# A change to a kernel

A Trainium2 kernel in Tile for eight cores. Each change is traced through the code before it is run; then its result is given, and at the end why.

## The reference

~~~python
import math
import jax, jax.numpy as jnp
from jax import lax
import numpy as np
D_MODEL = 2048
BATCH = 1
SEQ = 512
DEPTH = 1
HEAD_DIM = 64
A_Q_HEADS = 16
A_KV_HEADS = 4
A_GROUP = A_Q_HEADS // A_KV_HEADS
WINDOW = 128
B_HEADS = 16
BLOCK = 128
D_FF = ((8 * D_MODEL // 3 + 255) // 256) * 256
EPS = 1e-6
A_Q_W = A_Q_HEADS * HEAD_DIM
A_KV_W = A_KV_HEADS * HEAD_DIM
B_W = B_HEADS * HEAD_DIM
IN_SPLITS = (A_Q_W, A_KV_W, A_KV_W, B_W, B_W, B_W, D_MODEL, D_MODEL)
IN_WIDTH = sum(IN_SPLITS)
IN_OFFSETS = tuple(int(o) for o in np.cumsum(IN_SPLITS)[:-1])
kernel_name = "hybrid_swa_sink_stickbreaking_gated"
def rmsnorm(x, g):
    xf = x.astype(jnp.float32)
    inv = lax.rsqrt(jnp.mean(xf * xf, axis=-1, keepdims=True) + EPS)
    return (xf * inv * g.astype(jnp.float32)).astype(x.dtype)
def alibi_slopes(n_heads):
    h = jnp.arange(1, n_heads + 1, dtype=jnp.float32)
    return jnp.exp2(-8.0 * h / n_heads)
def sliding_window_attention(q, k, v, sinks):
    B, S = q.shape[0], q.shape[1]
    nb = S // BLOCK
    qb = q.reshape(B, nb, BLOCK, A_KV_HEADS, A_GROUP, HEAD_DIM)
    kb = k.reshape(B, nb, BLOCK, A_KV_HEADS, HEAD_DIM)
    vb = v.reshape(B, nb, BLOCK, A_KV_HEADS, HEAD_DIM)
    pad_k = jnp.zeros_like(kb[:, :1])
    pad_v = jnp.zeros_like(vb[:, :1])
    kk = jnp.concatenate([jnp.concatenate([pad_k, kb[:, :-1]], axis=1), kb], axis=2)
    vv = jnp.concatenate([jnp.concatenate([pad_v, vb[:, :-1]], axis=1), vb], axis=2)
    scale = 1.0 / math.sqrt(HEAD_DIM)
    s = jnp.einsum('bnqhgd,bnkhd->bnhgqk', qb, kk).astype(jnp.float32) * scale
    qi = jnp.arange(BLOCK)[:, None]
    ki = jnp.arange(2 * BLOCK)[None, :]
    dist = (BLOCK + qi - ki)
    blk = jnp.arange(nb)[:, None, None]
    valid = (dist >= 0) & (dist < WINDOW)
    valid = valid[None] & ((blk > 0) | (ki[None] >= BLOCK))
    slopes = alibi_slopes(A_Q_HEADS).reshape(A_KV_HEADS, A_GROUP)
    s = s - slopes[:, :, None, None] * dist.astype(jnp.float32)[None, None]
    s = jnp.where(valid[None, :, None, None], s, -jnp.inf)
    sink = sinks.astype(jnp.float32).reshape(A_KV_HEADS, A_GROUP)[None, None, :, :, None, None]
    sink = jnp.broadcast_to(sink, s.shape[:-1] + (1,))
    p = jax.nn.softmax(jnp.concatenate([s, sink], axis=-1), axis=-1)[..., :-1]
    o = jnp.einsum('bnhgqk,bnkhd->bnqhgd', p.astype(v.dtype), vv)
    return o.reshape(B, S, A_Q_W)
def stick_breaking_attention(q, k, v):
    B, S = q.shape[0], q.shape[1]
    nb = S // BLOCK
    scale = 1.0 / math.sqrt(HEAD_DIM)
    qb = q.reshape(B, nb, BLOCK, B_HEADS, HEAD_DIM).transpose(1, 0, 2, 3, 4)
    kpos = jnp.arange(S)
    def one_block(args):
        qblk, i = args
        z = jnp.einsum('bqhd,bkhd->bhqk', qblk, k).astype(jnp.float32) * scale
        tpos = i * BLOCK + jnp.arange(BLOCK)
        causal = kpos[None, :] < tpos[:, None]
        log_beta = jax.nn.log_sigmoid(z)
        log_fail = jnp.where(causal, jax.nn.log_sigmoid(-z), 0.0)
        suffix = lax.cumsum(log_fail, axis=3, reverse=True) - log_fail
        a = jnp.where(causal, jnp.exp(log_beta + suffix), 0.0)
        return jnp.einsum('bhqk,bkhd->bqhd', a.astype(v.dtype), v)
    o = lax.map(one_block, (qb, jnp.arange(nb)))
    return o.transpose(1, 0, 2, 3, 4).reshape(B, S, B_W)
def swiglu(h, w_in, w_down):
    gu = h @ w_in
    gate, up = jnp.split(gu, 2, axis=-1)
    return (jax.nn.silu(gate) * up) @ w_down
def setup_float32(seed: int = 0) -> dict:
    key = jax.random.key(0)
    ks = jax.random.split(key, 12)
    f32 = jnp.float32
    def w(k, shape, fan_in):
        return jax.random.normal(k, shape, f32) * (fan_in ** -0.5)
    def gain(k, shape):
        return 1.0 + 0.02 * jax.random.normal(k, shape, f32)
    return {
        "x": jax.random.normal(ks[0], (BATCH, SEQ, D_MODEL), f32),
        "norm_mix_g": gain(ks[1], (DEPTH, D_MODEL)),
        "w_in": w(ks[2], (DEPTH, D_MODEL, IN_WIDTH), D_MODEL),
        "sink_logits": 0.5 * jax.random.normal(ks[3], (DEPTH, A_Q_HEADS), f32),
        "w_branch_a": w(ks[4], (DEPTH, A_Q_W, D_MODEL), A_Q_W),
        "w_branch_b": w(ks[5], (DEPTH, B_W, D_MODEL), B_W),
        "w_out": w(ks[6], (DEPTH, D_MODEL, D_MODEL), D_MODEL),
        "norm_ffn_g": gain(ks[7], (DEPTH, D_MODEL)),
        "w_ffn_in": w(ks[8], (DEPTH, D_MODEL, 2 * D_FF), D_MODEL),
        "w_ffn_down": w(ks[9], (DEPTH, D_FF, D_MODEL), D_FF),
        "norm_final_g": gain(ks[10], (D_MODEL,)),
    }
def reference_float32(x, norm_mix_g, w_in, sink_logits, w_branch_a, w_branch_b, w_out,
              norm_ffn_g, w_ffn_in, w_ffn_down, norm_final_g):
    B, S, _ = x.shape
    for layer in range(DEPTH):
        h = rmsnorm(x, norm_mix_g[layer])
        proj = h @ w_in[layer]
        qa, ka, va, qb, kb, vb, ga, gb = jnp.split(proj, IN_OFFSETS, axis=-1)
        ya = sliding_window_attention(
            qa.reshape(B, S, A_Q_HEADS, HEAD_DIM),
            ka.reshape(B, S, A_KV_HEADS, HEAD_DIM),
            va.reshape(B, S, A_KV_HEADS, HEAD_DIM),
            sink_logits[layer]) @ w_branch_a[layer]
        yb = stick_breaking_attention(
            qb.reshape(B, S, B_HEADS, HEAD_DIM),
            kb.reshape(B, S, B_HEADS, HEAD_DIM),
            vb.reshape(B, S, B_HEADS, HEAD_DIM)) @ w_branch_b[layer]
        merged = jax.nn.sigmoid(ga) * ya + jax.nn.sigmoid(gb) * yb
        x = x + merged @ w_out[layer]
        x = x + swiglu(rmsnorm(x, norm_ffn_g[layer]), w_ffn_in[layer], w_ffn_down[layer])
    return rmsnorm(x, norm_final_g)
_drawn_inputs = setup_float32
def setup_float32(seed=0):
    import zlib
    import numpy as np
    out = dict(_drawn_inputs(seed))
    spreads = {}
    factors = {'norm_mix_g': 5.139, 'sink_logits': 16.011, 'norm_ffn_g': 4.046, 'norm_final_g': 8.205}
    for name, (base, spread) in spreads.items():
        noise = np.random.default_rng([zlib.crc32(name.encode()), seed]).standard_normal(out[name].shape)
        drawn = base * np.exp(spread * noise) if base else spread * noise
        out[name] = __import__('jax').numpy.asarray(drawn.astype(out[name].dtype))
    for name, factor in factors.items():
        out[name] = (out[name] * factor).astype(out[name].dtype)
    return out
def setup_inputs():
    return {k: jnp.asarray(v).astype(jnp.bfloat16) for k, v in setup_float32(0).items()}
def reference(**inputs):
    out = reference_float32(**{k: v.astype(jnp.float32) for k, v in inputs.items()})
    return jax.tree.map(lambda v: v.astype(jnp.bfloat16), out)
~~~

## The kernel

This version passes the check below.

~~~python
import numpy as np
from concourse import bass, mybir
BF = mybir.dt.bfloat16
F16 = mybir.dt.float16
F32 = mybir.dt.float32
ACTF = mybir.ActivationFunctionType
ALU = mybir.AluOpType
AX = mybir.AxisListType
PSUM = bass.MemoryType.PSUM
EIGHT = ("core_a", "core_b", "hbm")
D = 2048
KT = 16
S = 512
CH = 256
NEG = -1.0e30
EPS = 1e-6
def input_shard_spec():
    return {
        "x": (None, None, EIGHT),
        "norm_mix_g": (None, EIGHT),
        "sink_logits": (None, EIGHT),
        "w_branch_a": (None, None, EIGHT),
        "w_branch_b": (None, None, EIGHT),
        "w_out": (None, None, EIGHT),
        "norm_ffn_g": (None, EIGHT),
        "w_ffn_down": (None, None, EIGHT),
        "norm_final_g": (EIGHT,),
    }
def _bias_table():
    q = np.arange(128)[:, None]
    k = np.arange(256)[None, :]
    dist = 128 + q - k
    valid = (dist >= 0) & (dist < 128)
    tab = np.empty((8, 128, 2, 256), np.float32)
    for c in range(8):
        for h in range(2):
            slope = 2.0 ** (-8.0 * (2 * c + h + 1) / 16)
            tab[c, :, h, :] = np.where(valid, -slope * dist, NEG)
    return tab.reshape(8 * 128, 512)
def kernel(tc, ins, outs):
    nc = tc.nc
    out = outs[0]
    G = [list(range(8))]
    import contextlib
    es = contextlib.ExitStack()
    with es:
        P = lambda name, **kw: es.enter_context(tc.tile_pool(name=name, **kw))
        cst = P("cst", bufs=1)
        wts = P("wts", bufs=1)
        big = P("big", bufs=1)
        reg = P("reg", bufs=1)
        mgp = P("mgp", bufs=1)
        wk = P("wk", bufs=2)
        ps_mm = P("ps_mm", bufs=2, space=PSUM)
        ps_z = P("ps_z", bufs=4, space=PSUM)
        ps_pt = P("ps_pt", bufs=1, space=PSUM)
        ps_o = P("ps_o", bufs=1, space=PSUM)
        es.enter_context(tc.manual_schedule())
        def ld(dst, src):
            nc.sync.dma_start(out=dst, in_=src)
        xown = cst.tile([128, 4, 256], BF, name="xown")
        xr = ins["x"][0].rearrange("(t p) c -> p t c", p=128)
        for i in range(2):
            ld(xown[:, 2 * i:2 * i + 2, :], xr[:, 2 * i:2 * i + 2, :])
        gmb = cst.tile([128, 2], BF, name="gmb")
        nc.scalar.dma_start(out=gmb[:], in_=ins["norm_mix_g"][0].rearrange("(t p) -> p t", p=128))
        apid = nc.scalar.partition_id()
        ahalf = apid // 2
        pid = nc.sync.partition_id()
        half_pid = pid // 2
        nc.scalar.preload_act_table_set("natural_log_exp_and_others")
        identb = cst.tile([128, 128], BF, name="identb")
        nc.gpsimd.memset(identb[:], 0.0)
        nc.gpsimd.affine_select(
            out=identb[:], in_=identb[:], compare_op=ALU.not_equal, fill=1.0, base=0,
            pattern=[[-1, 128]], channel_multiplier=1,
        )
        ones = cst.tile([128, 128], BF, name="ones")
        nc.vector.memset(ones[:], 1.0)
        nones = cst.tile([128, 128], F16, name="nones")
        nc.vector.memset(nones[:], -1.0)
        mhalf = cst.tile([128, 4], F32, name="mhalf")
        nc.vector.memset(mhalf[:], -0.5)
        qp = {b: cst.tile([128, 2, S], F16, name=f"qp{b}") for b in "AB"}
        vA = cst.tile([128, 4, 256], BF, name="vA")
        vB = cst.tile([128, 4, 256], BF, name="vB")
        w_in = ins["w_in"][0]
        def wcols(c0, n):
            return w_in[:, bass.ds(c0, n)].rearrange("(k p) c -> p k c", p=128)
        wq = {}
        for nm, o, n in (("qB", 0, 128), ("kB", 4096, 128), ("v", 8192, 192), ("qA", 14336, 128)):
            wq[nm] = reg.tile([128, KT, n], BF, name="w" + nm, offset=o)
        wg = [reg.tile([128, KT, 256], BF, name=f"wg{b}", offset=22528 + 8192 * b) for b in range(2)]
        def ghalf(pid_, t):
            return w_in[:, bass.ds(pid_ * 256 + 4608, 256)].rearrange("(r t p) c -> t p r c", t=2, p=128)[t]
        nc.scalar.dma_start(out=wg[0][:, 0:KT:2, :], in_=ghalf(apid, 0))
        def warm(n):
            wm = ps_o.tile([128, 512], F32, name="o")
            for _ in range(n):
                nc.tensor.matmul(
                    wm[:], lhsT=ones[:], rhs=ones[:].unsqueeze(1).broadcast_to([128, 4, 128]), start=True, stop=True
                )
        XS = 2.0 ** -6
        gms = cst.tile([128, 2], F32, name="gms")
        nc.vector.tensor_scalar_mul(gms[:], gmb[:], XS)
        hm = cst.tile([128, 2, S], F16, name="hm")
        hT = [reg.tile([128, 8, S], F16, name=f"hT{t}", offset=38912 + 8192 * t) for t in range(2)]
        ssx = cst.tile([128, 4], F32, name="ssx")
        ssxa = cst.tile([128, 8, 4], F32, name="ssxa")
        warm(4)
        for c in range(2):
            for t in range(2):
                tp = ps_z.tile([128, CH], BF, name="z")
                for o in range(2):
                    nc.tensor.transpose(
                        tp[:, o * 128:(o + 1) * 128], xown[:, 2 * c + o, t * 128:(t + 1) * 128], identb[:]
                    )
                if t == 0:
                    nc.vector.tensor_scalar_mul(hm[:, 0, c * CH:(c + 1) * CH], tp[:], gms[:, 0:1])
                else:
                    nc.scalar.activation(hm[:, 1, c * CH:(c + 1) * CH], tp[:], ACTF.Copy, scale=gms[:, 1:2])
        warm(8)
        junk = wts.tile([128, 4, 256], BF, name="jx", offset=16384)
        for i in range(4):
            if i < 2:
                nc.scalar.activation(junk[:, i, :], xown[:, i, :], ACTF.Square, accum_out=ssx[:, i:i + 1])
            else:
                nc.vector.scalar_tensor_tensor(
                    out=junk[:, i, :], in0=xown[:, i, :], scalar=1.0, in1=xown[:, i, :],
                    op0=ALU.mult, op1=ALU.mult, accum_out=ssx[:, i:i + 1],
                )
        def bcast(dst, src, pat):
            sm = sems.pop(0)
            inc = cc.remote_dma_broadcast_einops(dst, src, remote_sem=sm, repeat=pat)
            cc.wait_inc(sm, inc, acquire=[dst])
        def hold(tile_):
            nc.gpsimd.memset(tile_, 0.0)
        hTs = {(t, c): hT[t][:, :, c * CH:(c + 1) * CH] for t in range(2) for c in range(2)}
        shared = [*hTs.values(), ssxa[:]]
        with tc.collective(replica_groups=G, shared_outs=shared, sems=5) as cc:
            sems = list(cc.sems)
            for t, c in hTs:
                bcast(hTs[t, c], hm[:, t, c * CH:(c + 1) * CH], "R p f -> S p R f")
                if (t, c) == (0, 0):
                    hold(wg[0][:, 1, 0:2])
            bcast(ssxa[:], ssx[:], "R p f -> S p R f")
        ntri = cst.tile([128, 128], F16, name="ntri")
        nc.gpsimd.affine_select(
            out=ntri[:], in_=nones[:], compare_op=ALU.is_ge, fill=0.0, base=0,
            pattern=[[-1, 128]], channel_multiplier=1,
        )
        maskB = cst.tile([128, 128], BF, name="maskB")
        nc.gpsimd.memset(maskB[:], 0.0)
        nc.gpsimd.affine_select(
            out=maskB[:], in_=maskB[:], compare_op=ALU.is_gt, fill=NEG, base=0,
            pattern=[[1, 128]], channel_multiplier=-1,
        )
        for t in (qp["B"], vB, qp["A"], vA):
            nc.vector.memset(t[:], 0.0)
        ident16 = cst.tile([128, 128], F16, name="ident16")
        nc.vector.tensor_copy(ident16[:], identb[:])
        ld(wg[0][:, 1:KT:2, :], ghalf(pid, 1))
        ld(wq["qA"][:], wcols(pid * 128, 128))
        ld(wq["v"][:, :, 0:64], wcols((pid % 2) * 256 + half_pid * 64 + 1024, 64))
        ld(wq["v"][:, :, 64:192], wcols(pid * 128 + 3584, 128))
        ld(wq["qB"][:], wcols(pid * 128 + 1536, 128))
        ld(wq["kB"][:], wcols(pid * 128 + 2560, 128))
        bias = cst.tile([128, 2, 256], F32, name="bias")
        btab = nc.inline_tensor(_bias_table(), name="btab")
        ld(bias[:], btab[bass.ds(pid * 128, 128), :].rearrange("p (h k) -> p h k", h=2))
        sink = cst.tile([128, 2], BF, name="sink")
        ld(sink[:], ins["sink_logits"][0].partition_broadcast(128))
        gff = cst.tile([128, 2], BF, name="gff")
        ld(gff[:], ins["norm_ffn_g"][0].rearrange("(t p) -> p t", p=128))
        gfin = cst.tile([128, 256], BF, name="gfin")
        ld(gfin[:], ins["norm_final_g"][:].partition_broadcast(128))
        negsink = cst.tile([128, 2, 2], F32, name="negsink")
        sinkf = cst.tile([128, 2, 2], F32, name="sinkf")
        gfff = cst.tile([128, 2], F32, name="gfff")
        inv4 = cst.tile([128, 4], F32, name="inv4")
        epsx = cst.tile([128, 1], F32, name="epsx")
        nc.vector.memset(epsx[:], EPS * XS * XS)
        invx = cst.tile([128, S], F32, name="invx")
        def rms_x():
            ms = wk.tile([128, 4], F32, name="ms")
            nc.vector.tensor_reduce(out=ms[:], in_=ssxa[:].rearrange("p r o -> p o r"), axis=AX.X, op=ALU.add)
            nc.scalar.activation(inv4[:], ms[:], ACTF.Ln, scale=XS * XS / D, bias=epsx[:])
            nc.scalar.activation(inv4[:], inv4[:], ACTF.Exp, scale=-0.5)
            inv_split(inv4, invhl)
        invhl = cst.tile([128, 2, 4], BF, name="invhl")
        def inv_split(inv, hl):
            nc.vector.tensor_copy(hl[:, 0], inv[:])
            nc.vector.tensor_tensor(out=hl[:, 1], in0=inv[:], in1=hl[:, 0], op=ALU.subtract)
        def inv_spread(hl, ib):
            for o in range(hl.shape[2]):
                for m in range(2):
                    nc.tensor.matmul(
                        ib[:, o * 128:(o + 1) * 128], lhsT=hl[:, m, o:o + 1].broadcast_to([128, 128]), rhs=identb[:],
                        start=m == 0, stop=m == 1,
                    )
        def rms_spread():
            ib = ps_z.tile([128, S], F32, name="z")
            inv_spread(invhl, ib)
            nc.scalar.copy(invx[:], ib[:])
        kT = {b: cst.tile([128, S], F16, name=f"kT{b}") for b in "AB"}
        KS = [(t, r) for t in range(2) for r in range(8)]
        def mm_kb(acc, w, col, lo, hi):
            for n in range(lo, hi):
                t, r = KS[n]
                nc.tensor.matmul(
                    acc[:], lhsT=w[:, 2 * r + t, col:col + 128], rhs=hT[t][:, r, :], start=n == 0, stop=n == KT - 1
                )
                yield 0.262
        def q_evac(b, acc):
            for h in range(2):
                nc.vector.scalar_tensor_tensor(
                    out=qp[b][64 * h:64 * h + 64, h, :], in0=acc[64 * h:64 * h + 64], scalar=0.125,
                    in1=invx[64 * h:64 * h + 64], op0=ALU.mult, op1=ALU.mult,
                )
        def run(it):
            for _ in it:
                pass
        OTm = {(b, c): cst.tile([128, CH], BF, name=f"OTm{b}{c}") for b in "AB" for c in range(2)}
        OT = {}
        for i, (b, c) in enumerate(OTm):
            OT[b, c] = big.tile([128, 8, CH], BF, name=f"OT{b}{c}", offset=i * 4096)
        sg = [cst.tile([128, 4, CH], F16, name=f"sg{c}") for c in range(2)]
        def filler():
            for t in range(2):
                acc = ps_mm.tile([128, S], F32, name="mm")
                yield from mm_kb(acc, wg[1], t * 128, 0, 16)
                g_evac(1, t, acc)
        kvm = cst.tile([128, 4, 64], F16, name="kvm")
        kvall = big.tile([128, 8, 4, 64], F16, name="kvall", offset=0)
        kdup = cst.tile([128, 4, 128], F16, name="kdup")
        def project_v():
            for i0 in range(2):
                va = ps_mm.tile([128, 2, 192], F32, name="mm")
                for o in range(2):
                    i = 2 * i0 + o
                    for n, (t, r) in enumerate(KS):
                        nc.tensor.matmul(
                            va[:, o, :], lhsT=hT[t][:, r, i * 128:(i + 1) * 128], rhs=wq["v"][:, 2 * r + t, :],
                            start=n == 0, stop=n == KT - 1,
                        )
                for o in range(2):
                    i = 2 * i0 + o
                    nc.scalar.activation(kvm[:, i, :], va[:, o, 0:64], ACTF.Copy, scale=inv4[:, i:i + 1])
                for o in range(2):
                    i = 2 * i0 + o
                    nc.vector.tensor_scalar_mul(
                        vB[:, i, :].rearrange("p (a z) -> p a z", z=64)[:, 0:4:3, :],
                        va[:, o, 64:192].rearrange("p (a z) -> p a z", a=2), inv4[:, i:i + 1],
                    )
        def k_pick():
            for d in range(2):
                nc.scalar.copy(
                    kdup[:, :, 64 * d:64 * d + 64], kvall[:, bass.ds(ahalf * 2, 1), :, :].rearrange("p o i z -> p (o i) z")
                )
        def v_pick():
            for d in range(2):
                nc.scalar.copy(
                    vA[:, :, 192 * d:192 * d + 64],
                    kvall[:, bass.ds(ahalf * 2 + 1, 1), :, :].rearrange("p o i z -> p (o i) z"),
                )
        def kA_tr():
            tp = ps_pt.tile([128, 4, 128], F16, name="pt")
            for i in range(4):
                nc.tensor.transpose(tp[:, i, :], kdup[:, i, :], ident16[:])
            nc.scalar.copy(kT["A"][:], tp[:].rearrange("p i t -> p (i t)"))
        def g_evac(b, t, acc):
            for c in range(2):
                nc.vector.tensor_tensor(
                    out=sg[c][:, 2 * b + t, :], in0=acc[:, c * CH:(c + 1) * CH], in1=invx[:, c * CH:(c + 1) * CH],
                    op=ALU.mult,
                )
        FL = filler()
        spent = [0.0]
        def fill(us):
            end = spent[0] + us
            while spent[0] < end:
                v = next(FL, None)
                if v is None:
                    return
                spent[0] += v
        accg = [ps_mm.tile([128, S], F32, name="mm") for _ in range(2)]
        def mm_quarter(m, t, c):
            for r in range(8):
                nc.tensor.matmul(
                    accg[m][:, c * CH:(c + 1) * CH], lhsT=wg[0][:, 2 * r + t, m * 128:(m + 1) * 128],
                    rhs=hTs[t, c][:, r, :], start=t == 0 and c == 0 and r == 0, stop=t == 1 and c == 1 and r == 7,
                )
        for c in range(2):
            for m in range(2):
                mm_quarter(m, 0, c)
        for m in range(2):
            mm_quarter(m, 1, 0)
        rms_x()
        for m in range(2):
            mm_quarter(m, 1, 1)
        rms_spread()
        for m in range(2):
            g_evac(0, m, accg[m])
        acc = ps_mm.tile([128, S], F32, name="mm")
        run(mm_kb(acc, wq["qA"], 0, 0, 16))
        q_evac("A", acc)
        project_v()
        with tc.collective(replica_groups=G, shared_outs=[kvall[:]], sems=1, stream="kv") as cc:
            sems = list(cc.sems)
            bcast(kvall[:], kvm[:], "R p i z -> S p R i z")
            hold(wg[1][:, 0, 0:2])
        ld(wg[1][:], wcols(pid * 256 + 6656, 256))
        wbr = [reg.tile([128, 8, 256], BF, name=f"wbr{b}", offset=55296 + 4096 * b) for b in range(2)]
        ld(wbr[0][:], ins["w_branch_a"][0].rearrange("(k p) c -> p k c", p=128))
        ld(wbr[1][:], ins["w_branch_b"][0].rearrange("(k p) c -> p k c", p=128))
        wo = reg.tile([128, KT, 256], BF, name="wo", offset=63488)
        ld(wo[:], ins["w_out"][0].rearrange("(k p) c -> p k c", p=128))
        wfa = wts.tile([128, KT, 2, 256], BF, name="wfa", offset=0)
        wfb = wts.tile([128, KT, 896], BF, name="wfb", offset=16384)
        w_ff = ins["w_ffn_in"][0]
        def fcols(c0, n):
            return w_ff[:, bass.ds(c0, n)].rearrange("(k p) c -> p k c", p=128)
        for g in range(2):
            ld(wfa[:, :, g, :], fcols(pid * 704 + 5632 * g, 256))
        nc.vector.tensor_scalar_mul(negsink[:], sink[:].unsqueeze(1).broadcast_to([128, 2, 2]), -1.0)
        nc.vector.tensor_copy(sinkf[:], sink[:].unsqueeze(1).broadcast_to([128, 2, 2]))
        GR = [[3, 2], [1], [0]]
        units = [(h, g) for g in range(3) for h in range(2)]
        zt, segs_of, sp_of, a_of = {}, {}, {}, {}
        for u in units:
            segs, w = [], 0
            for kb in GR[u[1]]:
                segs.append((kb, w))
                w += S - 128 * kb
            segs_of[u] = (segs, w)
        Lt = {}
        def b_z(u):
            h, g = u
            segs, w = segs_of[u]
            z = ps_z.tile([128, S], F32, name="z")
            zt[u] = z
            for kb, o in segs:
                nc.tensor.matmul(
                    z[:, o:o + S - 128 * kb], lhsT=kT["B"][:, kb * 128:(kb + 1) * 128], rhs=qp["B"][:, h, kb * 128:S],
                    start=o == 0, stop=False,
                )
                nc.tensor.matmul(
                    z[:, o:o + 128], lhsT=identb[:], rhs=maskB[:], start=False, stop=kb == segs[-1][0]
                )
            L = big.tile([128, S], F32, name=f"L{units.index(u) % 4}", offset=8192 + 2048 * (units.index(u) % 4))
            Lt[u] = L
            nc.vector.tensor_scalar_min(L[:, 0:w], z[:, 0:w], 30.0)
        def b_log(*us):
            for u in us:
                L, w = Lt[u], segs_of[u][1]
                nc.scalar.activation(L[:, 0:w], L[:, 0:w], ACTF.Exp)
            for u in us:
                L, w = Lt[u], segs_of[u][1]
                nc.scalar.activation(L[:, 0:w], L[:, 0:w], ACTF.Ln, bias=1.0)
        def b_sp(u):
            h, g = u
            segs, w = segs_of[u]
            sp = mgp.tile([128, S], F16, name=f"sp{h}{g}", offset=1024 * (3 * h + g))
            nc.vector.tensor_tensor(out=sp[:, 0:w], in0=zt[u][:, 0:w], in1=Lt[u][:, 0:w], op=ALU.max)
            for kb, o in segs:
                sp_of[h, kb] = (sp, o)
        def b_back(u):
            h, g = u
            segs, w = segs_of[u]
            z = zt[u]
            for kb, o in segs:
                sp, so = sp_of[h, kb]
                n = S - 128 * kb
                later = [k2 for k2 in range(kb + 1, 4)]
                end = kb == segs[-1][0]
                nc.tensor.matmul(
                    z[:, o:o + n], lhsT=ntri[:], rhs=sp[:, so:so + n], start=False, stop=end and not later,
                    skip_group_check=True,
                )
                for k2 in later:
                    s2, o2 = sp_of[h, k2]
                    n2 = S - 128 * k2
                    nc.tensor.matmul(
                        z[:, o + n - n2:o + n], lhsT=nones[:], rhs=s2[:, o2:o2 + n2], start=False,
                        stop=end and k2 == 3, skip_group_check=True,
                    )
            a = mgp.tile([128, S], BF, name=f"a{h}{g}", offset=1024 * (6 + 3 * h + g))
            nc.scalar.activation(a[:, 0:w], z[:, 0:w], ACTF.Exp)
            for kb, o in segs:
                a_of[h, kb] = (a, o)
        def b_out():
            ob = ps_o.tile([128, S], F32, name="o")
            seq = sorted(a_of, key=lambda t: (t[1], t[0]))
            for n, (h, kb) in enumerate(seq):
                a, o = a_of[h, kb]
                nc.tensor.matmul(
                    ob[64 * h:64 * h + 64, kb * 128:S], lhsT=vB[:, kb, h * 192:h * 192 + 64], rhs=a[:, o:o + S - 128 * kb],
                    start=n < 2, stop=n >= len(seq) - 2,
                )
            for c in range(2):
                nc.vector.tensor_copy(OTm["B", c][:], ob[:, c * CH:(c + 1) * CH])
        ast = {}
        def a_score(i):
            q0 = i * 128
            ks = 128 if i == 0 else 0
            sc = ps_z.tile([128, 2, 256], F32, name="z")
            for h in range(2):
                nc.tensor.matmul(
                    sc[:, h, ks:256], lhsT=qp["A"][:, h, q0:q0 + 128],
                    rhs=kT["A"][:, 128 * (i - 1) + ks:128 * (i + 1)], start=True, stop=True,
                )
            sb = reg.tile([128, 2, 256], F32, name=f"sb{i}", offset=22528 + 2048 * i)
            for h in range(2):
                nc.vector.tensor_tensor_reduce(
                    sb[:, h, ks:256], sc[:, h, ks:256], bias[:, h, ks:256], scale=-1.0, scalar=negsink[:, 0, h:h + 1],
                    op0=ALU.add, op1=ALU.min, accum_out=nm4[i // 2][:, i % 2, h:h + 1],
                )
            ast[i] = [ks, sb]
        nm4 = [cst.tile([128, 2, 2], F32, name=f"nm4{pr}") for pr in range(2)]
        es4 = [cst.tile([128, 2, 2], F32, name=f"es4{pr}") for pr in range(2)]
        l4 = [cst.tile([128, 2, 2], F32, name=f"l4{pr}") for pr in range(2)]
        def a_exp(pr):
            nm, es_, l = nm4[pr], es4[pr], l4[pr]
            nc.vector.tensor_tensor(out=es_[:], in0=sinkf[:], in1=nm[:], op=ALU.add)
            for o in range(2):
                i = 2 * pr + o
                ks, sb = ast[i]
                p = reg.tile([128, 2, 256], F16, name=f"p{i}", offset=14336 + 1024 * i)
                for h in range(2):
                    nc.scalar.activation(
                        p[:, h, ks:256], sb[:, h, ks:256], ACTF.Exp, scale=-1.0, bias=nm[:, o, h:h + 1],
                        accum_out=l[:, o, h:h + 1]
                    )
                ast[i] = [ks, p]
            nc.scalar.activation(es_[:], es_[:], ACTF.Exp)
        def a_norm(pr):
            es_, l = es4[pr], l4[pr]
            nc.vector.tensor_tensor(out=l[:], in0=l[:], in1=es_[:], op=ALU.add)
            nc.vector.reciprocal(l[:], l[:])
            for o in range(2):
                i = 2 * pr + o
                dg = reg.tile([128, 2, 128], F16, name=f"dg{i}", offset=20480 + 512 * i)
                for h in range(2):
                    nc.vector.tensor_scalar_mul(dg[:, h, :], ident16[:], l[:, o, h:h + 1])
                ast[i].append(dg)
        def a_tr(i):
            ks, p, dg = ast[i]
            pt_ps = ps_pt.tile([128, 2, 2, 128], F32, name="pt")
            b0 = ks // 128
            for h in range(2):
                for kb in range(b0, 2):
                    nc.tensor.matmul(
                        pt_ps[:, h, kb, :], lhsT=p[:, h, kb * 128:(kb + 1) * 128], rhs=dg[:, h, :], start=True, stop=True
                    )
            pt = wk.tile([128, 2, 2, 128], BF, name="ptsb")
            nc.scalar.copy(pt[:, :, b0:2, :], pt_ps[:, :, b0:2, :])
            ast[i] = pt
        def a_out(c):
            oa = ps_o.tile([128, 2, 128], F32, name="o")
            seq = [(o, h, kb) for o in range(2) for kb in range(2) for h in range(2) if c or o or kb]
            for n, (o, h, kb) in enumerate(seq):
                i = 2 * c + o
                first = kb == 0 or i == 0
                nc.tensor.matmul(
                    oa[64 * h:64 * h + 64, o, :], lhsT=vA[:, i - 1 + kb, h * 192:h * 192 + 64], rhs=ast[i][:, h, kb, :],
                    start=first, stop=kb == 1,
                )
            nc.vector.tensor_copy(OTm["A", c][:], oa[:].rearrange("p o q -> p (o q)"))
        u = units
        MGm = [[cst.tile([128, CH], BF, name=f"MGm{c}{t}") for t in range(2)] for c in range(2)]
        MG = [[mgp.tile([128, 8, CH], BF, name=f"MG{c}{t}", offset=8192 * c + 4096 * t) for t in range(2)] for c in range(2)]
        accq = ps_mm.tile([128, S], F32, name="mm")
        run(mm_kb(accq, wq["qB"], 0, 0, 14))
        k_pick()
        v_pick()
        kA_tr()
        run(mm_kb(accq, wq["qB"], 0, 14, 16))
        acck = ps_mm.tile([128, S], F32, name="mm")
        run(mm_kb(acck, wq["kB"], 0, 0, 2))
        a_score(0)
        a_score(1)
        a_exp(0)
        a_score(2)
        a_score(3)
        a_exp(1)
        q_evac("B", accq)
        a_norm(0)
        run(mm_kb(acck, wq["kB"], 0, 2, 16))
        a_norm(1)
        nc.vector.tensor_tensor(out=kT["B"][:], in0=acck[:], in1=invx[:], op=ALU.mult)
        a_tr(0)
        fill(0.6)
        a_tr(1)
        fill(0.6)
        a_out(0)
        with tc.collective(replica_groups=G, shared_outs=[OT["A", c][:] for c in range(2)], sems=2, stream="otA") as cc:
            sems = list(cc.sems)
            bcast(OT["A", 0][:], OTm["A", 0][:], "R p f -> S p R f")
            for n in range(4):
                b_z(u[n])
            a_tr(2)
            b_log(u[0], u[1])
            fill(0.6)
            a_tr(3)
            b_sp(u[0])
            b_sp(u[1])
            b_log(u[2])
            fill(0.8)
            b_back(u[0])
            b_back(u[1])
            a_out(1)
            bcast(OT["A", 1][:], OTm["A", 1][:], "R p f -> S p R f")
            hold(wfb[:, 0, 0:2])
            ld(wfb[:, :, 0:448], fcols(pid * 704 + 256, 448))
        b_log(u[3])
        fill(1.0)
        b_z(u[4])
        b_z(u[5])
        b_log(u[4], u[5])
        b_sp(u[2])
        b_sp(u[3])
        fill(1.6)
        b_back(u[2])
        b_back(u[3])
        b_sp(u[4])
        b_sp(u[5])
        fill(0.8)
        b_back(u[4])
        b_back(u[5])
        fill(0.8)
        b_out()
        with tc.collective(replica_groups=G, shared_outs=[OT["B", c][:] for c in range(2)], sems=2, stream="otB") as cc:
            sems = list(cc.sems)
            for c in range(2):
                bcast(OT["B", c][:], OTm["B", c][:], "R p f -> S p R f")
            nc.vector.tensor_copy(gfff[:], gff[:])
            fill(1000)
            for c in range(2):
                for t in range(2):
                    nc.scalar.activation(sg[c][:, t::2, :], sg[c][:, t::2, :], ACTF.Sigmoid)
        shared = [m[:] for mm in MG for m in mm]
        with tc.collective(replica_groups=G, shared_outs=shared, sems=4, stream="mg") as cc:
            sems = list(cc.sems)
            def br_mm(acc, c, t, bi):
                for r in range(8):
                    nc.tensor.matmul(
                        acc[:, bi, :], lhsT=wbr[bi][:, r, t * 128:(t + 1) * 128], rhs=OT["AB"[bi], c][:, r, :],
                        start=r == 0, stop=r == 7,
                    )
            def br_merge(acc, c, t):
                m1 = wk.tile([128, 2, CH], F32, name="m1")
                nc.vector.tensor_tensor(out=m1[:], in0=acc[:], in1=sg[c][:, t::2, :], op=ALU.mult)
                nc.vector.tensor_tensor(out=MGm[c][t][:], in0=m1[:, 0, :], in1=m1[:, 1, :], op=ALU.add)
                bcast(MG[c][t][:], MGm[c][t][:], "R p f -> S p R f")
            for c in range(2):
                accs = [ps_mm.tile([128, 2, CH], F32, name="mm") for _ in range(2)]
                if c == 0:
                    br_mm(accs[0], c, 0, 0)
                    br_mm(accs[1], c, 1, 0)
                for t in range(2):
                    if c:
                        br_mm(accs[t], c, t, 0)
                    br_mm(accs[t], c, t, 1)
                    br_merge(accs[t], c, t)
        H2m = [[cst.tile([128, CH], BF, name=f"H2m{c}{t}") for t in range(2)] for c in range(2)]
        H2 = [[big.tile([128, 8, CH], BF, name=f"H2{c}{t}", offset=c * 8192 + t * 4096) for t in range(2)] for c in range(2)]
        x2b = [cst.tile([128, 2, CH], BF, name=f"x2b{c}") for c in range(2)]
        ssm = [cst.tile([128, 2], F32, name=f"ssm{c}") for c in range(2)]
        ssa = [cst.tile([128, 8, 2], F32, name=f"ssa{c}") for c in range(2)]
        act = {
            (c, j): reg.tile([128, 8, CH], BF, name=f"act{c}{j}", offset=22528 + (6 * c + j) * 4096)
            for c in range(2) for j in range(6)
        }
        ym = [cst.tile([128, 256], BF, name=f"ym{t}") for t in range(4)]
        ssy = [cst.tile([128, 2], F32, name=f"ssy{t}") for t in range(4)]
        ssya = [cst.tile([128, 8, 2], F32, name=f"ssya{t}") for t in range(4)]
        HALVES = [[(0, 256)]] * 3 + [[(0, 128), (128, 256)]]
        epst = cst.tile([128, 1], F32, name="epst")
        nc.vector.memset(epst[:], EPS)
        ya = [mgp.tile([128, 8, 256], BF, name=f"ya{t}", offset=4096 * t) for t in range(4)]
        wd = reg.tile([128, 8, 5, 256], BF, name="wd", offset=0)
        wdh = reg.tile([128, 4, 256], BF, name="wdh", offset=20480)
        wdn = ins["w_ffn_down"][0]
        wdr = wdn.rearrange("(r f) c -> r f c", r=8)
        wdp = wdn.rearrange("(i o f) c -> o f i c", i=4, o=2)
        shared = [*(h[:] for hh in H2 for h in hh), ssa[0][:]]
        with tc.collective(replica_groups=G, shared_outs=shared, sems=5, stream="late") as cc:
            sems = list(cc.sems)
            sqs = {}
            def out_tile(c, t):
                acc = ps_mm.tile([128, CH], F32, name="mm")
                for o in range(2):
                    nc.tensor.matmul(
                        acc[:, o * 128:(o + 1) * 128], lhsT=xown[:, 2 * c + o, t * 128:(t + 1) * 128],
                        rhs=identb[:], start=o == 0, stop=False,
                    )
                for n, (tk, r) in enumerate(KS):
                    nc.tensor.matmul(
                        acc[:], lhsT=wo[:, 2 * r + tk, t * 128:(t + 1) * 128], rhs=MG[c][tk][:, r, :],
                        start=False, stop=n == KT - 1,
                    )
                nc.vector.tensor_scalar_mul(H2m[c][t][:], acc[:], gfff[:, t:t + 1])
                if t == 0:
                    sqs[c] = wk.tile([128, 2, CH], BF, name="pb")
                nc.scalar.activation(sqs[c][:, t, :], acc[:], ACTF.Square)
                nc.scalar.copy(x2b[c][:, t, :], acc[:])
                bcast(H2[c][t][:], H2m[c][t][:], "R p f -> S p R f")
            def ss_part(c):
                sp_ = ps_pt.tile([128, 2], F32, name="pt")
                for o in range(2):
                    for t in range(2):
                        nc.tensor.matmul(
                            sp_[:, o:o + 1], lhsT=sqs[c][:, t, o * 128:(o + 1) * 128], rhs=ones[:, 0:1],
                            start=t == 0, stop=t == 1,
                        )
                nc.vector.tensor_copy(ssm[c][:], sp_[:])
                bcast(ssa[c][:], ssm[c][:], "R p o -> S p R o")
            out_tile(0, 0)
            out_tile(0, 1)
            out_tile(1, 0)
            ss_part(0)
            hold(wfb[:, 0, 448:896])
            ld(wfb[:, :, 512:896], fcols(pid * 704 + 5632 + 256, 384))
            ld(wfb[:, :, 448:512], fcols(pid * 704 + 5632 + 640, 64))
            out_tile(1, 1)
            nc.scalar.preload_act_table_set("silu_and_others")
        def ffw(j, g, k):
            if j < 2:
                return wfa[:, k, g, j * 128:(j + 1) * 128]
            c0 = 512 * g + (j - 2) * 128
            return wfb[:, k, c0:c0 + 128]
        inv2s = {}
        def inv_pre(c):
            ms = wk.tile([128, 2], F32, name="ms2")
            nc.vector.tensor_reduce(out=ms[:], in_=ssa[c][:].rearrange("p r o -> p o r"), axis=AX.X, op=ALU.add)
            nc.vector.tensor_scalar(out=ms[:], in0=ms[:], scalar1=1.0 / D, scalar2=EPS, op0=ALU.mult, op1=ALU.add)
            inv2 = inv2s[c] = wk.tile([128, 2], F32, name="inv2")
            nc.gpsimd.tensor_tensor(out=inv2[:], in0=ms[:], in1=mhalf[:, 0:2], op=ALU.pow)
        inv_pre(0)
        shared = [*(a[:] for a in act.values()), *(y[:] for y in ya), *(s_[:] for s_ in ssya), ssa[1][:]]
        with tc.collective(replica_groups=G, shared_outs=shared, sems=22, stream="later") as cc:
            sems = list(cc.sems)
            invb = {}
            def inv_bc(c):
                inv2 = inv2s[c]
                ib_ps = ps_z.tile([128, CH], F32, name="z")
                hl = wk.tile([128, 2, 2], BF, name="hl")
                inv_split(inv2, hl)
                inv_spread(hl, ib_ps)
                invb[c] = wk.tile([128, CH], F32, name="invb")
                nc.scalar.copy(invb[c][:], ib_ps[:])
            def ffn_mm(c, j):
                if j == 5:
                    acc = ps_z.tile([128, CH], F32, name="z")
                    for n, (t, r) in enumerate(KS):
                        nc.tensor.matmul(
                            acc[:], lhsT=wfb[:, 2 * r + t, 384:512], rhs=H2[c][t][:, r, :],
                            start=n == 0, stop=n == KT - 1,
                        )
                    return 64, acc[0:64], acc[64:128]
                acc = ps_z.tile([128, 2, CH], F32, name="z")
                for g in range(2):
                    if g == 1 and c == j == 0:
                        ss_part(1)
                        inv_bc(0)
                    for n, (t, r) in enumerate(KS):
                        nc.tensor.matmul(
                            acc[:, g, :], lhsT=ffw(j, g, 2 * r + t), rhs=H2[c][t][:, r, :],
                            start=n == 0, stop=n == KT - 1,
                        )
                return 128, acc[:, 0, :], acc[:, 1, :]
            def ffn_act(c, j, n, ga, ua):
                ia, iu = (invb[c][0:64], invb[c][64:128]) if j == 5 else (invb[c][:], invb[c][:])
                am = wk.tile([128, CH], BF, name=("am0", "am1", "ptsb")[j % 3])
                gt = wk.tile([128, CH], F32, name="gt")
                nc.vector.tensor_tensor(out=gt[0:n], in0=ga, in1=ia, op=ALU.mult)
                sl = wk.tile([128, CH], F32, name="sl")
                nc.scalar.activation(sl[0:n], gt[0:n], ACTF.Silu)
                ut = wk.tile([128, CH], F32, name="lb")
                nc.vector.tensor_tensor(out=ut[0:n], in0=ua, in1=iu, op=ALU.mult)
                nc.vector.tensor_tensor(out=am[0:n], in0=sl[0:n], in1=ut[0:n], op=ALU.mult)
                bcast(act[c, j][0:n], am[0:n], "R p f -> S p R f")
            for c in range(2):
                for j in ((0, 1, 2, 3, 4, 5), (0, 1, 5, 2, 3, 4))[c]:
                    got = ffn_mm(c, j)
                    if c == 0 and j == 3:
                        inv_pre(1)
                    if c == 0 and j == 4:
                        inv_bc(1)
                    ffn_act(c, j, *got)
                    if c == 0 and j == 1:
                        hold(wd[:, 0, 0, 0:2])
                        for r in range(8):
                            ld(wd[:, r], wdr[r, 0:640, :].rearrange("(j p) c -> p j c", p=128))
                        ld(wdh[0:64], wdp[0, 640:704])
                        ld(wdh[64:128], wdp[1, 640:704])
                    if (c, j) == (0, 5) or (c, j) == (1, 2):
                        nc.vector.tensor_copy(act[c, 5][64:128, 0:8:2, :], act[c, 5][0:64, 1:8:2, :])
            inv3s, obs = {}, {}
            def down(tt):
                c, o = divmod(tt, 2)
                tok = slice(o * 128, (o + 1) * 128)
                hv = HALVES[tt]
                for n, (a, b) in enumerate(hv):
                    if n:
                        store(tt - 1)
                    y = ps_mm.tile([128, b - a], F32, name="mm")
                    t0, t1 = a // 128, b // 128
                    for t in range(t0, t1):
                        nc.tensor.matmul(
                            y[:, t * 128 - a:(t + 1) * 128 - a], lhsT=x2b[c][:, t, tok], rhs=identb[:],
                            start=t == t0, stop=False,
                        )
                    for i in range(4):
                        nc.tensor.matmul(
                            y[:], lhsT=act[c, 5][:, 2 * i, tok], rhs=wdh[:, i, a:b], start=False, stop=False
                        )
                    for j in range(5):
                        for r in range(8):
                            nc.tensor.matmul(
                                y[:], lhsT=act[c, j][:, r, tok], rhs=wd[:, r, j, a:b], start=False,
                                stop=j == 4 and r == 7,
                            )
                    jk = wk.tile([128, 256], BF, name="jk")
                    nc.scalar.activation(jk[:, 0:b - a], y[:], ACTF.Square, accum_out=ssy[tt][:, n:n + 1])
                    nc.vector.tensor_tensor(out=ym[tt][:, a:b], in0=y[:], in1=gfin[:, a:b], op=ALU.mult)
                    if n == len(hv) - 1:
                        bcast(ssya[tt][:, :, 0:n + 1], ssy[tt][:, 0:n + 1], "R p f -> S p R f")
                    bcast(ya[tt][:, :, a:b], ym[tt][:, a:b], "R p f -> S p R f")
            def norm(tt):
                n = len(HALVES[tt])
                ms = wk.tile([128, 1], F32, name="ms3")
                nc.vector.tensor_reduce(out=ms[:], in_=ssya[tt][:, :, 0:n], axis=AX.XY, op=ALU.add)
                inv3 = inv3s[tt] = wk.tile([128, 1], F32, name="inv3")
                nc.scalar.activation(inv3[:], ms[:], ACTF.Ln, scale=1.0 / D, bias=epst[:])
                nc.scalar.activation(inv3[:], inv3[:], ACTF.Exp, scale=-0.5)
            def store(tt):
                inv3 = inv3s[tt]
                ob = big.tile([128, D], BF, name=f"ob{tt}", offset=4096 * tt)
                src = ya[tt][:].rearrange("p r f -> p (r f)")
                dst = out[0, tt * 128:(tt + 1) * 128, :]
                nc.vector.tensor_scalar_mul(ob[:, 0:1664], src[:, 0:1664], inv3[:])
                nc.scalar.activation(ob[:, 1664:D], src[:, 1664:D], ACTF.Copy, scale=inv3[:])
                nc.sync.dma_start(out=dst[:, 0:1664], in_=ob[:, 0:1664])
                nc.scalar.dma_start(out=dst[:, 1664:D], in_=ob[:, 1664:D])
            nc.scalar.preload_act_table_set("natural_log_exp_and_others")
            for tt in range(4):
                down(tt)
                if 0 < tt < 3:
                    store(tt - 1)
                norm(tt)
            store(3)
~~~

## The check

Each version is built for the chip and then run in the instruction-level simulator with its race detector on. The run must end, and the outputs must be finite and agree with the reference within bounds. A version can fail by a data race, a semaphore race, a deadlock, NaN or inf, wrong values, a read of memory that it has not written, or a refusal by the build. The simulator fills memory that was never written with NaN and refuses most reads of bytes that still belong to an earlier tile. Tile gives a tile its slot at its first write; tiles of one tag take their slots in the order in which the code first writes them, while other ready work may be reordered; a deadlock over slots is found when the kernel is built. The race detector takes semaphore waits and drains, with what follows from them, as order. Queue order serves between TensorE's matmuls and transposes, except in the row-tile case below; on another engine it does not order a compute instruction's write after an earlier compute instruction's read, whatever the distance. It also counts as data races, when nothing orders them, two engines on one PSUM bank and 32-partition quadrant, reads included; two matmuls from different row tiles of one tiling mode into one bank and quadrant; and two Pool instructions in which different Q7 cores both read or both write the same 16 partitions, the cores being counted from each operand's start partition. A wait on an engine's compute instruction covers its earlier compute instructions. Most reads of SBUF or PSUM bytes last written under another tensor's name are refused, padding included.

## Change 1, to the kernel above

~~~diff
--- before.py
+++ after.py
@@ -103,10 +103,17 @@
         XS = 2.0 ** -6
         gms = cst.tile([128, 2], F32, name="gms")
         nc.vector.tensor_scalar_mul(gms[:], gmb[:], XS)
-        hm = cst.tile([128, 2, S], F16, name="hm")
-        hT = [reg.tile([128, 8, S], F16, name=f"hT{t}", offset=38912 + 8192 * t) for t in range(2)]
-        ssx = cst.tile([128, 4], F32, name="ssx")
-        ssxa = cst.tile([128, 8, 4], F32, name="ssxa")
+        hm = {(t, c): cst.tile([128, CH], F16, name=f"hm{t}{c}") for t, c in ((0, 0), (0, 1), (1, 1))}
+        hms = cst.tile([128, CH + 8], F16, name="hm10")
+        hm[1, 0] = hms[:, 0:CH]
+        ssx = hms[:, CH:CH + 8].bitcast(F32)
+        hT = {
+            (t, c): reg.tile([128, 8, CH], F16, name=f"hT{t}{c}", offset=38912 + 8192 * t + 4096 * c)
+            for t, c in ((0, 0), (0, 1), (1, 1))
+        }
+        hTs = cst.tile([128, 8, CH + 8], F16, name="hT10")
+        hT[1, 0] = hTs[:, :, 0:CH]
+        ssxa = hTs[:, :, CH:CH + 8].bitcast(F32)
         warm(4)
         for c in range(2):
             for t in range(2):
@@ -116,9 +123,11 @@
                         tp[:, o * 128:(o + 1) * 128], xown[:, 2 * c + o, t * 128:(t + 1) * 128], identb[:]
                     )
                 if t == 0:
-                    nc.vector.tensor_scalar_mul(hm[:, 0, c * CH:(c + 1) * CH], tp[:], gms[:, 0:1])
+                    nc.vector.tensor_scalar_mul(hm[0, c][:], tp[:], gms[:, 0:1])
+                    if c == 1:
+                        nc.vector.memset(wg[0][:, 1, 0:2], 0.0)
                 else:
-                    nc.scalar.activation(hm[:, 1, c * CH:(c + 1) * CH], tp[:], ACTF.Copy, scale=gms[:, 1:2])
+                    nc.scalar.activation(hm[1, c][:] if c else hm[1, 0], tp[:], ACTF.Copy, scale=gms[:, 1:2])
         warm(8)
         junk = wts.tile([128, 4, 256], BF, name="jx", offset=16384)
         for i in range(4):
@@ -135,15 +144,13 @@
             cc.wait_inc(sm, inc, acquire=[dst])
         def hold(tile_):
             nc.gpsimd.memset(tile_, 0.0)
-        hTs = {(t, c): hT[t][:, :, c * CH:(c + 1) * CH] for t in range(2) for c in range(2)}
-        shared = [*hTs.values(), ssxa[:]]
-        with tc.collective(replica_groups=G, shared_outs=shared, sems=5) as cc:
+        shared = [hT[0, 0][:], hT[0, 1][:], hTs[:], hT[1, 1][:]]
+        with tc.collective(replica_groups=G, shared_outs=shared, sems=4) as cc:
             sems = list(cc.sems)
-            for t, c in hTs:
-                bcast(hTs[t, c], hm[:, t, c * CH:(c + 1) * CH], "R p f -> S p R f")
-                if (t, c) == (0, 0):
-                    hold(wg[0][:, 1, 0:2])
-            bcast(ssxa[:], ssx[:], "R p f -> S p R f")
+            bcast(hT[0, 0][:], hm[0, 0][:], "R p f -> S p R f")
+            bcast(hT[0, 1][:], hm[0, 1][:], "R p f -> S p R f")
+            bcast(hTs[:], hms[:], "R p f -> S p R f")
+            bcast(hT[1, 1][:], hm[1, 1][:], "R p f -> S p R f")
         ntri = cst.tile([128, 128], F16, name="ntri")
         nc.gpsimd.affine_select(
             out=ntri[:], in_=nones[:], compare_op=ALU.is_ge, fill=0.0, base=0,
@@ -183,7 +190,7 @@
         invx = cst.tile([128, S], F32, name="invx")
         def rms_x():
             ms = wk.tile([128, 4], F32, name="ms")
-            nc.vector.tensor_reduce(out=ms[:], in_=ssxa[:].rearrange("p r o -> p o r"), axis=AX.X, op=ALU.add)
+            nc.vector.tensor_reduce(out=ms[:], in_=ssxa.rearrange("p r o -> p o r"), axis=AX.X, op=ALU.add)
             nc.scalar.activation(inv4[:], ms[:], ACTF.Ln, scale=XS * XS / D, bias=epsx[:])
             nc.scalar.activation(inv4[:], inv4[:], ACTF.Exp, scale=-0.5)
             inv_split(inv4, invhl)
@@ -207,9 +214,11 @@
         def mm_kb(acc, w, col, lo, hi):
             for n in range(lo, hi):
                 t, r = KS[n]
-                nc.tensor.matmul(
-                    acc[:], lhsT=w[:, 2 * r + t, col:col + 128], rhs=hT[t][:, r, :], start=n == 0, stop=n == KT - 1
-                )
+                for c in range(2):
+                    nc.tensor.matmul(
+                        acc[:, c * CH:(c + 1) * CH], lhsT=w[:, 2 * r + t, col:col + 128], rhs=hT[t, c][:, r, :],
+                        start=n == 0 and c == 0, stop=n == KT - 1 and c == 1,
+                    )
                 yield 0.262
         def q_evac(b, acc):
             for h in range(2):
@@ -240,7 +249,7 @@
                     i = 2 * i0 + o
                     for n, (t, r) in enumerate(KS):
                         nc.tensor.matmul(
-                            va[:, o, :], lhsT=hT[t][:, r, i * 128:(i + 1) * 128], rhs=wq["v"][:, 2 * r + t, :],
+                            va[:, o, :], lhsT=hT[t, i0][:, r, o * 128:(o + 1) * 128], rhs=wq["v"][:, 2 * r + t, :],
                             start=n == 0, stop=n == KT - 1,
                         )
                 for o in range(2):
@@ -288,7 +297,7 @@
             for r in range(8):
                 nc.tensor.matmul(
                     accg[m][:, c * CH:(c + 1) * CH], lhsT=wg[0][:, 2 * r + t, m * 128:(m + 1) * 128],
-                    rhs=hTs[t, c][:, r, :], start=t == 0 and c == 0 and r == 0, stop=t == 1 and c == 1 and r == 7,
+                    rhs=hT[t, c][:, r, :], start=t == 0 and c == 0 and r == 0, stop=t == 1 and c == 1 and r == 7,
                 )
         for c in range(2):
             for m in range(2):
~~~

### Trace

**1. Hunks in order.**
- Tiles: `hm` becomes three `[128,256]` F16 tiles plus `hms` `[128,264]`, whose last 8 columns are `ssx` as 4 F32. `hT` becomes three `reg` tiles plus `hTs` (`hT10`, `cst`, `[128,8,264]`), whose tail is `ssxa`.
- Transpose evacuation: new destinations. A DVE memset of `wg[0][:, 1, 0:2]` is added at c == 1, t == 0.
- First collective: 4 semaphores and 4 broadcasts instead of 5. The Pool `hold` is gone.
- `rms_x`: reads `ssxa` as an access pattern.
- `mm_kb`: two 256-column matmuls per k tile, both in one `mm` bank.
- `project_v` and `mm_quarter`: index `hT[t, c]`.

**2. Names and keys.** Does any line still use the old forms? `hm[t, c]` has keys (0,0), (0,1), (1,1) as tiles and (1,0) as an access pattern. The evacuation uses `hm[0, c][:]` and `hm[1, c][:] if c else hm[1, 0]`, which cover all four. `hT` has the same four keys. Its readers `mm_kb`, `project_v` and `mm_quarter` all index a pair, then `[:, r, :]` or `[:, r, o*128:(o+1)*128]`. The old `hTs` dictionary was read only in the first collective and in `mm_quarter`, both of which are changed. No stale read remains.

**3. Bitcast layout.** `hms[:, 256:264]` starts at byte 512 of its tile and holds 16 bytes, so 4 F32. For `hTs[:, :, 256:264]`, row r has its tail at 528r + 512: 512 for r=0, 2624 for r=4, 4208 for r=7. All are multiples of 4, and the row step of 264 F16 is 132 F32. The Trainium skill's SBUF page requires an operand to start at a multiple of its element size; that holds. Last byte: 4208 + 16 = 4224, the row's end. `ssxa.rearrange("p r o -> p o r")` is a `[128,4,8]` F32 read, as before. `accum_out` is still F32, so no low-precision accumulation arises.

**4. Is `hms` fully written before it is sent?** Columns 0:256 come from the ACT copy at c=0, t=1. `ssx[:, 0]` and `[:, 1]` come from ACT, `[:, 2]` and `[:, 3]` from DVE. That is 512 + 16 = 528 bytes, with no unwritten tail inside `hms[:]`. All four square operations stand before `bcast(hTs[:], hms[:], ...)`, and Tile makes the broadcast wait for these writers. ACT and DVE write disjoint bytes of the tile. The halves of F32 values seen as F16 may be NaN patterns, but the broadcast has F16 on both sides, so it is a byte move without a cast. Arithmetic reads those bytes only through the F32 view. No matmul slice reaches column 256: `hT[1, 0]` is `hTs[:, :, 0:CH]`.

**5. Broadcast and semaphores.** `sems=4`; the pops are (0,0), (0,1), `hTs`, (1,1): four. Each has its own semaphore, with `acquire=[dst]`. `shared` lists the same four destinations. The source `[128,264]` maps under `"R p f -> S p R f"` to `[128,8,264]`, so shapes agree. The third wait covers both `hT[1,0]` and `ssxa`, since both are parts of `hTs[:]`. Could the third broadcast hold up its own inputs? Its writers are ACT and DVE instructions that precede the collective and need only `xown`, `gms` and PSUM. No cycle.

**6. The removed hold and the new memset.** Did the Pool memset carry a needed order? It wrote `wg[0][:, 1, 0:2]`, which `ld(wg[0][:, 1:KT:2, :], ghalf(pid, 1))` then overwrites; its effect was to delay that load. The DVE memset writes the same 4 bytes at k=1 (512 to 516) and the load follows in program order, so Tile still orders the write after it. The earlier ACT-queue DMA fills `wg[0][:, 0:KT:2, :]`: k=0 is bytes 0 to 512 and k=2 starts at 1024. They are disjoint. The zeros are replaced before any k=1 matmul reads them. The delay is merely shorter.

**7. `mm_kb` accumulation.** First trip n=0: c=0 has `start=True` on columns 0:256, c=1 has `start=False` on 256:512. Does the second half accumulate onto stale data? The skill's PSUM page says a first matmul clears the bits over the whole 2 KiB bank in the quadrants written. The output is 128 partitions, so all four quadrants clear. The c=1 matmul at n=0 finds clear bits and overwrites. At n=7 both add. At n=15, c=1 carries `stop`. TensorE executes matmuls in program order. Nothing else starts a group in that bank midway: in the `accq` split 0..14, 14..16, `kA_tr` uses the `pt` bank and `acck` has its own slot. Each bank has a single start, and `mm_quarter` already accumulates in the same form. `lhsT` is repeated for both halves, with the same 128 columns.

**8. Token mapping.** `project_v`: i = 2*i0 + o, old columns i*128. For i=0: `hT[t,0]`, 0:128. For i=2: `hT[t,1]`, 0:128 is tokens 256:384. For i=3: `hT[t,1]`, 128:256 is tokens 384:512. Correct. In `mm_kb`, c=1 goes to columns 256:512, matching tokens 256:512.

**9. `reg` offsets.** hT00 38912, hT01 43008, hT11 38912 + 8192 + 4096 = 51200 to 55296. `wg[1]` ends at 38912 and `wbr0` starts at 55296, so there is no overlap. Bytes 47104 to 51200 are now unused until `act[1,0]` (22528 + 6*4096 = 47104). Its eight rows are filled by its broadcast before `down` reads them. No read depended on the old tile there.

**10. Space.** `reg` ends at 71680, `wts` at 16384 + 28672 = 45056, `big` 16384, `mgp` 16384: 149504.
- `wk` per buffer: ptsb 1024, m1 2048, pb 1024, invb 1024, am0 and am1 1024, gt, sl and lb 3072, jk 512, six small tags at 32 each 192. That is 9920, twice 19840.
- `cst` before: the tiles of 64 bytes and more sum to 36864, plus 25 small tiles at 32, 800, giving 37664. Change: hm 2048 becomes 3*512 + 544 = 2080; ssx −32; ssxa −128; hT10 +4224. Net +4096, giving 41760.

Total 149504 + 19840 + 41760 = 211104. The skill's SBUF page gives 224 − 16 = 208 KiB = 212992 usable. 1888 bytes remain. Small builder constants would still fit; any larger hidden reservation is not visible.

**11. Operand legality.** The DVE memset is to SBUF. The ACT copy from a BF16 PSUM transpose to an F16 SBUF slice is as before apart from its address. The `hT` operands of the matmuls are F16 SBUF with step 1 inside a row and a partition step of one tile row. All are legal.

**12. Weighing.** No fault follows from the printed lines. The riskiest new access is the F32 `ssxa` read out of the F16 tile `hT10`. It is closed by `bcast(hTs[:], hms[:], ...)` with `acquire=[dst]` over the whole tile and by 4-byte-aligned tails. Second is the start flag in `mm_kb`, closed by the whole-bank clear. The remaining doubts are the 1888-byte space margin and the builder's handling of a strided bitcast. The forecast is a pass.

Verdict before the run: it passes the check (chance of passing: 85 in 100).

### Result

The version produced NaN or inf.

~~~text
concourse.bass_interp.WorkerFailure: Worker process crashed during simulation: 3 (exit code 1), 6 (exit code 1)
Worker 3 raised bass_rust.NonfiniteError: hm10_163 has 17 nan elements, 0.05030776515151515%
(The other workers' errors are in this exception's `raised`, and on stderr.)
~~~

## Trying a fix

Worker 3 found 17 NaN in `hm10_163`; 17 of its 128 × 264 = 33792 F16 elements is the printed percentage. Workers 3 and 6 exited; no count is printed for 6. The change puts the F32 sums `ssx` into the tail of F16 `hms`, and `bcast(hTs[:], hms[:], ...)` reads all of it as F16. The 512 sums have 512 low halves; about one in 32 has an all-ones F16 exponent, about 16, nearly all NaN patterns. Likely this read is the one refused. The broadcast needs a finite view of both parts. F32 is one: an all-ones F32 exponent would need a nonfinite F16 in the pair's high half. Declaring `hms` and `hTs` F32, with F16 views of the activation columns, also covers a check by tile dtype.

~~~diff
--- before.py
+++ after.py
@@ -105,14 +105,14 @@
         nc.vector.tensor_scalar_mul(gms[:], gmb[:], XS)
         hm = {(t, c): cst.tile([128, CH], F16, name=f"hm{t}{c}") for t, c in ((0, 0), (0, 1), (1, 1))}
-        hms = cst.tile([128, CH + 8], F16, name="hm10")
-        hm[1, 0] = hms[:, 0:CH]
-        ssx = hms[:, CH:CH + 8].bitcast(F32)
+        hms = cst.tile([128, CH // 2 + 4], F32, name="hm10")
+        hm[1, 0] = hms[:, 0:CH // 2].bitcast(F16)
+        ssx = hms[:, CH // 2:CH // 2 + 4]
         hT = {
             (t, c): reg.tile([128, 8, CH], F16, name=f"hT{t}{c}", offset=38912 + 8192 * t + 4096 * c)
             for t, c in ((0, 0), (0, 1), (1, 1))
         }
-        hTs = cst.tile([128, 8, CH + 8], F16, name="hT10")
-        hT[1, 0] = hTs[:, :, 0:CH]
-        ssxa = hTs[:, :, CH:CH + 8].bitcast(F32)
+        hTs = cst.tile([128, 8, CH // 2 + 4], F32, name="hT10")
+        hT[1, 0] = hTs[:, :, 0:CH // 2].bitcast(F16)
+        ssxa = hTs[:, :, CH // 2:CH // 2 + 4]
         warm(4)
         for c in range(2):
~~~

The third broadcast now moves 132 F32 per partition, the same 528 bytes, and finite F16 pairs cannot form a nonfinite F32. Matmuls see only the 256 F16 activation columns, and `rms_x` sees native F32 sums. Space, semaphores and byte offsets stay the same. The new risk is the narrowing bitcast of the strided `hTs` slice; its last dimension has step 1, so it should scale cleanly. An unrelated fault behind the early stop remains possible. Chance of passing: 85 in 100.

The patched version passed the check.

The pass confirms that the arithmetic was sound and that the F32 declarations end the complaint; it does not show whether the checker goes by the tile's declared type or by the access's type, since the patch changes both. The patch only quiets the check: the same 528 bytes per partition are sent and read, untried on a chip. It adds no wait and gives up no part of the change; both tiles are mended.

## Why change 1 failed

The rule that decides the case is the check's own: NaN or inf fails a version, and the checker applies that to bit patterns in a tile that is only being copied. Before the change, `ssx` and `ssxa` were F32 tiles with a broadcast of their own, and `hm` held only finite F16 values, so no data was handled under a foreign type.

On a chip only the checker objects: the broadcast copies bytes with F16 on both sides, and arithmetic reads the tail only as F32.

The trace in hindsight. Step 4 went wrong. It saw the exact condition, "The halves of F32 values seen as F16 may be NaN patterns", and closed it with "it is a byte move without a cast. Arithmetic reads those bytes only through the F32 view." That assumed non-finite values are judged only where arithmetic uses them. The check stated that NaN or inf fails a version, and did not limit this to values that arithmetic uses. The tile was judged as F16, which was both its declared type and the type of the broadcast's access; the runs do not tell the two apart.

Step 4 could have counted the halves at risk from the printed lines. With about 16 expected on each of eight cores, a clean run was most unlikely under a check that takes these bytes as F16. Step 12 repeated the miss by closing `ssxa` with alignment and `acquire=[dst]` alone.

The space doubt in steps 10 and 12 is closed, since the build reached simulation and the repaired tiles take the same bytes. Steps 7 and 8, on the accumulation and the token mapping, are borne out by the patched version, which keeps those lines and passes.

To carry over. When F32 data is packed into a tile declared F16 and the whole tile is broadcast as F16, count how many halves would read as non-finite, because this checker can refuse bit patterns that no arithmetic uses. Declaring the tile F32, broadcasting it as F32 and viewing the finite F16 data inside it avoids the objection.
